# A change to a kernel

A Trainium2 kernel in raw Bass. Each change is traced through the code before it is run; then its result is given, and at the end why.

## The inputs

From the reference program:

~~~python
D_MODEL = 1024
BATCH = 1
SEQ = 256
DEPTH = 1
CTX_LEN = 256
GRID_W = 64
GLA_HEADS = 4
GLA_DK = 128
GLA_DV = 256
GLA_RANK = 16
GLA_TAU = 16.0
GLA_CHUNK = 64
GLA_QK = GLA_HEADS * GLA_DK
GLA_V = GLA_HEADS * GLA_DV
RET_HEADS = 4
RET_DK = 128
RET_DV = 256
RET_CHUNK = 128
RET_QK = RET_HEADS * RET_DK
RET_V = RET_HEADS * RET_DV
ROPE_BASE = 10000.0
N_GROUPS = 4
EXPERTS_PER_GROUP = 8
N_EXPERTS = N_GROUPS * EXPERTS_PER_GROUP
TOP_K = 2
EXPERT_FF = 256
MOE_BLOCK = 128
NORM_EPS = 1e-6
IN_SPLITS = (GLA_QK, GLA_QK, GLA_V, GLA_V, GLA_RANK, GLA_RANK,
             RET_QK, RET_QK, RET_V, RET_V, D_MODEL, D_MODEL)
IN_WIDTH = sum(IN_SPLITS)
HEAD_DIM = 64
ROPE_THETA = 10000.0
EPS = 1e-6
ATTN_SCALE = HEAD_DIM ** -0.5
Q_BLOCK = 128
DSA_HEADS = 8
DSA_Q_RANK = 256
DSA_KV_RANK = 128
IDX_HEADS = 8
IDX_DIM = 64
IDX_SCALE = IDX_HEADS ** -0.5 * IDX_DIM ** -0.5
DSA_TOPK_MAX = 256
NSA_HEADS = 8
NSA_KV_HEADS = 2
NSA_GROUP = NSA_HEADS // NSA_KV_HEADS
CMP_BLOCK = 32
def setup_inputs(seed=0):
    out = dict(first_inputs(seed))
    for name, value in second_inputs(seed + 1).items():
        if name != "x":
            out[name + "_2"] = value
    return out
def setup_inputs(seed=0):
    import zlib
    import numpy as np
    out = dict(_drawn_inputs(seed))
    spreads = {}
    factors = {'b_router_group': 8.0,
     'b_router_expert': 2.759,
     'norm1_g_2': 2.772,
     'dsa_cq_g_2': 3.261,
     'dsa_ckv_g_2': 8.0,
     'idx_k_ln_g_2': 3.867,
     'idx_k_ln_b_2': 4.706,
     'dsa_qn_g_2': 8.0,
     'dsa_kn_g_2': 8.0,
     'nsa_cmp_pe_2': 8.0,
     'nsa_qn_g_2': 8.0,
     'nsa_kn_g_2': 8.0,
     'norm2_g_2': 8.0,
     'mem_norm_g_2': 8.0,
     'xq_norm_g_2': 8.0,
     'xk_norm_g_2': 8.0,
     'norm3_g_2': 9.602}
    for name, (base, spread) in spreads.items():
        noise = np.random.default_rng([zlib.crc32(name.encode()), seed]).standard_normal(out[name].shape)
        drawn = base * np.exp(spread * noise) if base else spread * noise
        out[name] = __import__('jax').numpy.asarray(drawn.astype(out[name].dtype))
    for name, factor in factors.items():
        out[name] = (out[name] * factor).astype(out[name].dtype)
    return out
~~~

## The kernel

This version passes the check below. Parts that the changes do not touch are left out, as marked.

~~~python
import numpy as np
import concourse.bass as bass
from concourse import mybir
from contextlib import ExitStack
F32 = mybir.dt.float32
U32 = mybir.dt.uint32
ALU = mybir.AluOpType
ACT = mybir.ActivationFunctionType
AX = mybir.AxisListType
P = 128
L = 256
NT = L // P
D = 1024
KD = D // P
HEADS, DK, DV = 4, 128, 256
RANK = 16
TAU = 16.0
EPS = 1e-6
# ... lines 19 to 37 left out
TC = TW // KD
# ... lines 39 to 45 left out
    at, where = 0, {}
# ... lines 47 to 54 left out
        at, m = where[name]
# ... lines 56 to 102 left out
    def one(self):
        self.n += 1
        return self.n
# ... lines 106 to 111 left out
    at, where = 0, {}
# ... lines 113 to 118 left out
def plan():
    sums, freed = [], []
    def tile(*names):
        sums.extend(names)
        freed.append(("sum", len(sums)))
# ... lines 124 to 126 left out
    sums.extend(["xkT0", "xkT1"])
    freed.append(("xv", 1))
# ... lines 129 to 153 stand in the diff
    tile("gate0")
    for i in range(8):
        if i < 7:
            sums.append(f"fac{i + 1}")
            tile(f"gate{i + 1}")
# ... lines 159 to 167 stand in the diff
    sums.extend(["g2a", "g2b", "rc"])
    for name in ("mr0", "bg0", "br0", "mg1"):
        pair(name)
    sums.extend(["yt01", "yt00"])
# ... lines 172 to 197 left out
    for p in range(2):
        folded(f"ao{p}")
        freed.extend([(f"ao{p}.3",)] * 2)
    for j in range(2):
        tile(f"xq{j}")
# ... lines 203 to 222 stand in the diff
    colat, ncol = offsets(COLS)
    rowat, nrow = offsets(ROWS)
    st = ExitStack()
    with st:
        def sb(name, shape):
            return st.enter_context(nc.sbuf_tensor(name, shape, F32))
        def sem(name):
            return st.enter_context(nc.semaphore(name))
# ... lines 231 to 250 left out
        hv = sb("hv", [P, 16])
        hr = sb("hr", [P, 16])
        wukv = sb("wukv", [P, 128])
        memkv = sb("memkv", [P, 2048])
# ... lines 255 to 276 left out
        def region(at, *dims):
            n = int(np.prod(dims))
            v = arena[:, at:at + n]
            names = "abcd"[:len(dims)]
            if len(dims) == 1:
                return v
            return v.rearrange("p (%s) -> p %s" % (" ".join(names), " ".join(names)),
                               **{names[k]: dims[k] for k in range(1, len(dims))})
        ident, ones = C("ident"), C("ones")
        hl = hTl[:, :].rearrange("p (k t) -> p k t", k=KD)
        hc = hTc[:, :].rearrange("p (k t) -> p k t", k=KD)
        QK, V, ST, FA, LC, LL, CX, SC, GT = 0, 4096, 8192, 12288, 14336, 16384, 18432, 24576, 25600
# ... lines 289 to 292 left out
        lrT = region(QK + 2048, 512)
        sc32 = region(SC + 512, KD, 32)
        wlr = region(V + 2048, 1024)
# ... lines 296 to 302 stand in the diff
        gv, rv = region(V, NT, HEADS * DV), region(V + 2048, NT, HEADS * DV)
        sg, sr = region(ST, HEADS, 2, DV), region(ST + 2048, HEADS, 2, DV)
        kd_g, kd_r = region(FA, 2, NT, 512), region(LC, 2, NT, 512)
        fac = [region(FA, 2048), region(LC, 2048)]
        gkc, gvc = region(CX, NT, 512), region(CX + 1024, NT, 1024)
        rkc, rvc = region(CX + 3072, NT, 512), region(CX + 4096, NT, 1024)
        folds_l, folds_c = region(ST, 4, 4, P), region(ST + 2048, 4, 4, P)
        parts_l, parts_c = region(SC, 4, 256), region(GT, 4, 256)
# ... lines 311 to 318 left out
        ada2 = region(LL, 4 * TC)
# ... lines 320 to 384 left out
        pair_sum = region(9896, 2, 4)
# ... lines 386 to 391 stand in the diff
        xP = [region(LC + 512 * n, 512) for n in range(XH)]
# ... lines 393 to 395 left out
        ffh = region(LC, 32, L)
        turn_tables = C("decay")[:, 0:1536].rearrange("p (n f i e) -> p n f i e", n=6, f=2, i=NT)
        NSA_Q, DSA_Q, DSA_K, SLC_K, WIN_K, PLAIN = range(6)
        bank = [st.enter_context(nc.psum_tensor(f"bank{k}", [P, 512], F32)) for k in range(8)]
# ... lines 400 to 402 left out
        fsum = region(0, 16, 640)
# ... lines 404 to 410 left out
        rows_in, reload_in, bias_in, nfin_in = sem("rows_in"), sem("reload_in"), sem("bias_in"), sem("nfin_in")
# ... lines 412 to 422 stand in the diff
        head_var, head_root, og_ready = sem("head_var"), sem("head_root"), sem("og_ready")
# ... lines 424 to 441 left out
        raw_ready, raw_act, raw_dve = sem("raw_ready"), sem("raw_act"), sem("raw_dve")
# ... lines 443 to 457 left out
        ff_ready, ffo_done, x_final = sem("ff_ready"), sem("ffo_done"), sem("x_final")
        sig_ready = sem("sig_ready")
        rows_folded, weights_folded, part_ready, part_taken = (
            sem("rows_folded"), sem("weights_folded"), sem("part_ready"), sem("part_taken"))
        act_step, dve_step = sem("act_step"), sem("dve_step")
        TILES = ((0, 128), (128, 384))
        STEPS = 12
        def folded_at(name):
# ... lines 466 to 471 stand in the diff
                at = KV0 + 256 * (kind + 1) + 128 + HD * (p // 2)
# ... lines 473 to 476 left out
        def _(sp):
# ... lines 478 to 523 left out
            with sp.Fori(1, QUADS) as q:
                for h in range(2):
                    for s in range(RING):
# ... lines 527 to 531 left out
                        dst, landed = ((spare[s], spare_loaded[s]), (ring[:, p, :], tile_loaded[p]))[h]
                        sp.dma_start(dst, stream[q * (2 * RING) + (MOE_AT + RING * h + s)]).then_inc(landed, 16)
            sp.wait_ge(over_ready, 1)
            over = sp.value_load(over_i[0:1, 0:1], min_val=0, max_val=1)
            with sp.If(over > 0):
                sp.wait_ge(main.y_ready, 2 * PAIRS)
                with sp.Fori(0, L // CAP - 1) as r:
                    with sp.Fori(0, QUADS) as q:
                        for h in range(2):
                            for s in range(RING):
# ... lines 542 to 546 left out
                                dst, landed = ((spare[s], more_spare[s]), (ring[:, p, :], more_loaded[p]))[h]
                                sp.dma_start(dst, stream[q * (2 * RING) + (MOE_AT + RING * h + s)]).then_inc(landed, 16)
# ... lines 549 to 551 left out
            for b, (i, n) in enumerate(((0, 1), (1, 0), (0, 0), (1, 1))):
                sp.wait_ge(x_final, b + 1)
                sp.dma_start(out[0, P * i:P * i + P, 512 * n:512 * n + 512],
                             hlat[:, i, 512 * n:512 * n + 512]).then_inc(out_done, 16)
# ... lines 556 to 571 stand in the diff
            pool.wait_ge(y_done, 2)
# ... lines 573 to 599 left out
        def _(act):
# ... lines 601 to 604 left out
            def take(name):
                assert NO[name] == taken.n, (name, SUMS[taken.n])
                act.wait_ge(sum_ready, NO[name] + 1)
                return bank[NO[name] % NB]
            def copy(name, dst, func=ACT.Copy, scale=1.0, two=256):
                b = take(name)
                act.activation(dst, b[:, :].rearrange("p (a b) -> p a b", b=two), func, scale=scale).then_inc(sum_taken, 1)
                taken.one()
            def turn_scaled(name, dst, k, gain):
                b = take(name)
                for n in range(2):
                    act.activation(dst[:, 2 * k + n, :], b[:, 256 * n:256 * n + 256], ACT.Copy,
                                   scale=col(gain, 2 * k + n)).then_inc((act_step, sum_taken)[n], 1)
# ... lines 618 to 625 left out
            def row_squares(src, rows, junk=junk):
                for i in rows:
                    act.activation(junk, src[:, i, :], ACT.Square, accum_out=ss[:, i:i + 1]).then_inc(squares, 1)
                    act.wait_ge(squares, sq.one())
            act.wait_ge(cols_in, 16)
            for k in (0, 2):
                act.wait_ge(raw_ready, k + 1)
                for n in range(2):
                    ins = act.activation(mT2[:, 2 * k + n, :], bank[4 + k][:, 256 * n:256 * n + 256], ACT.Copy,
                                         scale=col("mem_norm", 2 * k + n))
# ... lines 636 to 642 stand in the diff
            act.wait_ge(means, 1)
            act.activation(rt[:, 0:2], ms[:, 0:2], ACT.Sqrt).then_inc(roots, 1)
            def copy_rows(name, dst, r):
                b = take(name)
# ... lines 647 to 670 left out
            for k in range(0, KD, 2):
                act.wait_ge(x_ready, k + 1)
                for c, h in ((1, hc), (0, hl)):
                    ins = act.activation(h[:, k, :], bank[(X_AT + k) % NB][:, 256 * (1 - c):256 * (1 - c) + 256], ACT.Identity,
                                         bias=mod1[:, 2 * k + c:2 * k + c + 1],
                                         scale=mod1[:, 16 + 2 * k + c:16 + 2 * k + c + 1])
                ins.then_inc(x_act, 1)
            act.wait_ge(xv_ready, 1)
            for i in range(NT):
                ins = act.activation(vx[:, i, TC:2 * TC], bank[7][:, 256 * i:256 * i + 256], ACT.Copy, scale=rM[:, i:i + 1])
# ... lines 681 to 704 stand in the diff
                for n in range(3):
                    if between and n:
                        between(n)
# ... lines 708 to 718 stand in the diff
            act.wait_ge(sum_taken, taken.n)
            for d in range(2):
                for s in range(2):
# ... lines 722 to 735 stand in the diff
                copy(f"sr{h}", sr[:, h, :, :])
            def decays(h):
                b = take(f"fac{h}")
# ... lines 739 to 743 left out
                act.activation(m[:, 0, :, 0:2], B[:, :, 63:256:128], ACT.Copy, scale=1.0 / TAU).then_inc(act_step, 1)
                step.one()
                act.activation(m[:, 0, 0, 2:3], B[:, 0, 127:128], ACT.Copy, scale=1.0 / TAU).then_inc(act_step, 1)
                step.one()
                act.activation(m[:, 0, 1, 2:3], B[:, 1, 128:129], ACT.Copy, scale=1.0 / TAU).then_inc(act_step, 1)
                act.wait_ge(act_step, step.one())
                act.activation(m[:, 1, :, :], m[:, 0, :, :], ACT.Copy, scale=-1.0).then_inc(act_step, 1)
                act.wait_ge(act_step, step.one())
                for d in range(2):
                    for i in range(2):
                        act.activation(f[:, d, 128 * i:128 * i + 128], B[:, d, 128 * i:128 * i + 128], ACT.Exp,
                                       scale=-1.0 / TAU, bias=m[:, 0, d, i:i + 1]).then_inc(act_step, 1)
                        step.one()
                        act.activation(f[:, d, 256 + 128 * i:384 + 128 * i], B[:, d, 128 * i:128 * i + 128], ACT.Exp,
                                       scale=1.0 / TAU, bias=m[:, 1, d, i:i + 1]).then_inc(act_step, 1)
                        step.one()
                    act.activation(f[:, d, 512:768], B[:, d, :], ACT.Exp, scale=-1.0 / TAU).then_inc(act_step, 1)
# ... lines 761 to 767 left out
                    if d == 0:
                        last.then_inc(act_step, 1)
# ... lines 770 to 778 left out
            for i in range(8):
# ... lines 780 to 783 left out
                if i < 7:
                    if i >= 1:
                        act.wait_ge(values_taken, i)
                    copy(f"gate{i + 1}", gate[(i + 1) % 2], func=ACT.Silu)
                else:
                    preload(ACT.Sqrt)
                    act.wait_ge(head_var, 1)
# ... lines 791 to 797 stand in the diff
                                       ACT.Copy).then_inc((act_step, sum_taken)[g == 3], 1)
                    for _ in range(3):
                        step.one()
                    taken.one()
            hvv = hv[:, :].rearrange("p (h i) -> p h i", h=8)
            def later_rows_scaled(n):
                act.wait_ge(head_var, 2)
                for h in ((0, 1, 2, 3), (4, 5, 6, 7))[n - 1]:
                    act.activation(og[1][:, h, :], og[1][:, h, :], ACT.Copy, scale=hvv[:, h, 1:2]).then_inc(head_root, 1)
            def gates_of(branch, p, between=None):
                s = sig[branch]
                folded(("mg", "mr")[branch] + str(p), [parts_l], [s[:, 0, 0:256]], between)
                act.wait_ge(sum_taken, taken.n)
# ... lines 811 to 816 left out
            for name in ("g1a", "g1b", "mod2"):
                b = take(name)
                if name == "mod2":
                    src = b[:, :].rearrange("p (s n g r) -> p s g n r", s=2, n=2, g=4)[:, :, :, :, 0]
                    dst = mod2[:, :].rearrange("p (s g n) -> p s g n", s=2, g=4)
                    for q in range(2):
                        act.activation(dst[:, q, :, :], src[:, q, :, :], ACT.Copy).then_inc((act_step, sum_taken)[q], 1)
# ... lines 824 to 1147 left out
            raw_turned("ff", 2, hT3, col("norm3", 4))
            raw_turned("ff", 3, hT3, col("norm3", 6))
            half_squares(2)
# ... lines 1151 to 1158 stand in the diff
            t = Count()
            done = Count()
            def tile():
                n = t.n
                pe.wait_ge(tile_loaded[n % RING], 16 * (n // RING + 1))
                t.one()
                return ring[:, n % RING, :].rearrange("p (k n) -> p k n", k=KD)
            def fresh(name):
                n = done.n
                assert NO[name] == n, (name, SUMS[n])
                if n >= NB:
                    pe.wait_ge(sum_taken, n - NB + 1)
                done.one()
                return bank[n % NB]
            def feature_rows(name, w, h):
                b = fresh(name)
                for n in range(2):
                    for k in range(KD):
                        mm = pe.matmul(b[:, 256 * n:256 * n + 256], w[:, k, 128 * n:128 * n + 128], h[:, k, :],
                                       start=(k == 0), stop=(k == KD - 1))
                mm.then_inc(sum_ready, 1)
            def token_rows(name, w, h):
                b = fresh(name)
                for i in range(NT):
                    for k in range(KD):
# ... lines 1184 to 1190 stand in the diff
                    done.one()
                def product(slot, lhs, rhs, start):
                    if start and at + slot >= NB:
                        pe.wait_ge(sum_taken, at + slot - NB + 1)
# ... lines 1195 to 1202 stand in the diff
                product(0, lambda h, f, k: f[:, 3, k, :], w1[:, 4:8, :], True).then_inc(part_ready, 1)
                pe.wait_ge(part_taken, part + 1)
                product(2, lambda h, f, k: h[:, 4 + k, 0:128], w0[:, 4:8, :], False).then_inc(part_ready, 1)
                pe.wait_ge(part_taken, part + 2)
                pe.wait_ge(weights_folded, fold + 1)
                product(0, lambda h, f, k: f[:, 0, k, :], w0[:, 0:4, :], False).then_inc(sum_ready, 1)
                pe.wait_ge(weights_folded, fold + 3)
                product(1, lambda h, f, k: f[:, 1, k, :], w1[:, 4:8, :], True).then_inc(sum_ready, 1)
                pe.wait_ge(part_taken, part + 3)
                product(2, lambda h, f, k: f[:, 2, k, :], w1[:, 0:4, :], True).then_inc(sum_ready, 1)
                pe.wait_ge(weights_folded, fold + 4)
                product(3, lambda h, f, k: h[:, 4 + k, 128:256], w0[:, 4:8, :], True).then_inc(sum_ready, 1)
# ... lines 1215 to 1306 left out
            pe.wait_ge(x_act, 3)
            for k in range(KD):
                pe.wait_ge((x_act, x_dve)[k % 2], k // 2 + 1)
                for j, h in ((0, hc), (1, hl)):
                    mm = pe.matmul(b[32 * j:32 * j + 32, 0:256], w[:, k, 0:32], h[:, k, :],
# ... lines 1312 to 1332 stand in the diff
            pe.wait_ge(consts_in, 16)
            after, before = C("after"), C("before")
            for d in range(2):
                for s in range(2):
# ... lines 1337 to 1339 left out
                    cross = (d == 0 and s == 0) or (d == 1 and s == 1)
                    mm = pe.matmul(b[:, :], tri, la[:, s, d, :], start=True, stop=not cross)
# ... lines 1342 to 1357 stand in the diff
                    b = fresh(f"{name}{h}")
# ... lines 1359 to 1416 left out
            folded("mg0", tile(), tile(), [(hl, folds_h)])
# ... lines 1418 to 1450 left out
            folded("mr0", tile(), tile(), [(hl, folds_h)])
# ... lines 1452 to 1455 left out
            folded("mg1", tile(), tile(), [(hl, folds_h)])
# ... lines 1457 to 1459 left out
            folded("mr1", tile(), tile(), [(hl, folds_h)])
# ... lines 1461 to 1858 left out
            for c in range(4):
# ... lines 1860 to 1862 left out
                        turn_raw(2 + k, bank[4 + 2 * k], bank[5 + 2 * k])
# ... lines 1864 to 1871 stand in the diff
                    mm.then_inc(part_ready, 1)
                return mm
            def ring_of(q):
                n = len(FREED) - 16 + q
# ... lines 1876 to 1882 left out
            def summed_products(q, which):
                w67, w1, w3, w4 = wsum[q % 2]
# ... lines 1885 to 1892 left out
                if 6 in which:
                    product(6, q, fsum[:, q, 384:512], w67[:, 0, :]).then_inc(ffo_done, 1)
# ... lines 1895 to 1914 left out
        def _(dve):
# ... lines 1916 to 1965 left out
            for k in range(1, KD, 2):
# ... lines 1967 to 1971 left out
                ins.then_inc(x_dve, 1)
            dve.tensor_tensor(fcol[:, :], cols_of("norm1"), cols_of("nfin"), ALU.mult).then_inc(fcol_ready, 1)
            def rows_fold(h, f, halves):
                for k, z in halves:
                    W(dve.tensor_tensor(f[:, 0, k:z, :], h[:, k:z, 128:256], h[:, 4 + k:4 + z, 128:256], ALU.add))
                    dve.tensor_tensor(f[:, 2, k:z, :], h[:, k:z, 0:128], h[:, k:z, 128:256], ALU.subtract)
                    W(dve.tensor_tensor(f[:, 1, k:z, :], f[:, 0, k:z, :], h[:, k:z, 0:128], ALU.subtract))
                    ins = dve.tensor_tensor(f[:, 3, k:z, :], h[:, 4 + k:4 + z, 0:128], f[:, 1, k:z, :], ALU.subtract)
                ins.then_inc(rows_folded, 1)
            def weights_fold(name, w0, w1):
                at, part, fold = folded_at(name)
                b11, b21, b12, b22 = w0[:, 0:4, :], w0[:, 4:8, :], w1[:, 0:4, :], w1[:, 4:8, :]
                dve.wait_ge(part_ready, part + 1)
                dve.tensor_tensor(b11, b12, b11, ALU.subtract).then_inc(weights_folded, 1)
                dve.tensor_tensor(b12, b22, b12, ALU.subtract).then_inc(weights_folded, 1)
                dve.wait_ge(part_ready, part + 2)
                dve.wait_ge(weights_folded, fold + 2)
                dve.tensor_tensor(b22, b22, b11, ALU.subtract).then_inc(weights_folded, 1)
                dve.wait_ge(part_ready, part + 3)
                dve.wait_ge(weights_folded, fold + 3)
                dve.tensor_tensor(b21, b22, b21, ALU.subtract).then_inc(weights_folded, 1)
            def ring_tiles(t):
                return [ring[:, (t + n) % RING, :].rearrange("p (k n) -> p k n", k=KD) for n in range(2)]
            def part_banks(at, c):
                return [bank[4 * c + (at + slot) % NB][:, 0:256] for slot in range(4)]
# ... lines 1997 to 2002 stand in the diff
                dve.wait_ge(sum_ready, at + 1)
                dve.wait_ge(part_taken, part + 2)
                for c, p in enumerate(parts):
                    b = part_banks(at, c)
                    S(dve.tensor_tensor(p[:, 1, :], b[0], p[:, 1, :], ALU.subtract))
                    step.one()
                dve.wait_ge(sum_ready, at + 2)
                for c, p in enumerate(parts):
                    b = part_banks(at, c)
                    S(dve.tensor_tensor(p[:, 2, :], b[1], p[:, 0, :], ALU.add))
# ... lines 2013 to 2019 stand in the diff
                    S(dve.tensor_tensor(p[:, 0, :], part_banks(at, c)[2], p[:, 2, :], ALU.add))
# ... lines 2021 to 2034 stand in the diff
            def settle():
                dve.wait_ge(dve_step, step.n)
            def block_of(v, at):
# ... lines 2038 to 2053 stand in the diff
                for s in range(2):
# ... lines 2055 to 2062 stand in the diff
                    dve.tensor_tensor(kd_r[:, d, s, :].rearrange("p (h k) -> p h k", h=HEADS),
                                      rkc[:, s, :].rearrange("p (h k) -> p h k", h=HEADS),
                                      kdec[:, d, s, :].unsqueeze(2).broadcast_to([P, HEADS, DK]),
# ... lines 2066 to 2071 stand in the diff
                q2 = gq[:, h, :].unsqueeze(1).broadcast_to([P, 2, L])
                k2 = gk[:, h, :].unsqueeze(1).broadcast_to([P, 2, L])
# ... lines 2074 to 2076 left out
                for d in range(2):
                    far, near = (128, 0) if d == 0 else (0, 128)
                    dve.tensor_tensor(F[:, d, 768:896], F[:, d, 768:896], gq[:, h, far:far + 128], ALU.mult).then_inc(dve_step, 1)
# ... lines 2080 to 2086 left out
            def ret_factors(i):
# ... lines 2088 to 2094 left out
                dve.tensor_tensor(rqk[:, h, :, :], rqk[:, h, :, :], cs, ALU.mult).then_inc(dve_step, 1)
# ... lines 2096 to 2110 left out
            for i in range(8):
# ... lines 2112 to 2130 left out
                for j in range(NT):
# ... lines 2132 to 2134 left out
                    dve.bn_aggr(mvv[:, i, j, :], stats[:, 6 * j:6 * j + 6]).then_inc(dve_step, 1)
# ... lines 2136 to 2148 left out
                if i == 3:
                    rows_fold(hl, folds_h, ((0, 4),))
# ... lines 2151 to 2162 stand in the diff
            def earlier_rows_scaled(*heads):
                for h in heads:
                    dve.tensor_scalar(og[0][:, h, :], og[0][:, h, :], hvv[:, h, 0:1], None, ALU.mult).then_inc(og_ready, 1)
# ... lines 2166 to 2168 left out
            weights_fold("mg0", *branch_tiles("mg0"))
# ... lines 2170 to 2191 left out
                    folded("mg1", branch_tiles("mg1"), [parts_l], [block_of(sig[0], 0)])
# ... lines 2193 to 2745 left out
            def weight_sums(q):
                n = len(FREED) - 16 + q
                w = ring[:, n % RING, :].rearrange("p (k n) -> p k n", k=2)
                w67, w1, w3, w4 = wsum[q % 2]
                dve.wait_ge(tile_loaded[n % RING], 16 * (n // RING + 1))
                if q >= 2:
                    dve.wait_ge(ffo_done, q - 1)
                dve.tensor_tensor(w3, w[:, 0, 512:1024], w[:, 1, 512:1024], ALU.subtract)
# ... lines 2754 to 2770 stand in the diff
            def contribute(m, i, n, sign, final=False):
# ... lines 2772 to 2800 left out
def column_tile(w, at, width=TC):
    t = np.zeros((P, KD, TC), w.dtype)
    t[:, :, :width] = w[:, at:at + width].reshape(KD, P, width).transpose(1, 0, 2)
    return t.reshape(P, TW)
def row_tile(w, at):
    return w[at:at + 256].reshape(2, P, 1024).transpose(1, 0, 2).reshape(P, TW)
def stream_of(a):
    ada, win = a["w_ada"][0], a["w_in"][0]
    s = [column_tile(a["w_xk_2"][0], 256 * j) for j in range(2)]
# ... lines 2810 to 2821 stand in the diff
        if i < 7:
            s.append(gate_tiles[i + 1])
# ... lines 2824 to 2826 left out
        for w, at in ((win, mga), (win, mga + 1024), (a["w_branch_gla"][0], 0), (a["w_branch_ret"][0], 0)):
# ... lines 2828 to 2833 left out
    at = 0
# ... lines 2835 to 2867 left out
    bias = np.concatenate([ba[2048:3072], ba[5120:6144], a["norm_final"]])
    cvec = np.stack([cl(a["c"][0]), cl(a["c_ctx"])], 2).reshape(P, KD * 2)
    wlr = np.zeros((65, 2048), np.float32)
    for own in range(2):
# ... lines 2872 to 2891 left out
~~~

## The check

Each version is built for the chip and then run in the instruction-level simulator with its race detector on. The run must end, and the outputs must be finite and agree with the reference within bounds. A version can fail by a data race, a semaphore race, a deadlock, NaN or inf, wrong values, a read of memory that it has not written, or a refusal by the build. The simulator fills memory that was never written with NaN and refuses most reads of bytes that still belong to an earlier tile.

## Change 1, to the kernel above

~~~diff
--- before.py
+++ after.py
@@ -129,25 +129,16 @@
     tile("lr")
     def folded(name):
         sums.extend(f"{name}.{n}" for n in range(4))
-    for i, name in enumerate(("gk0", "gq0", "gk1", "gq1")):
-        sums.extend([f"z{i}0", f"z{i}1"])
-        tile(name)
-        if name[1] == "k":
-            freed[-1] = ("gkc.3",)
-    folded("gkc")
-    for p in range(2):
-        folded(f"gv{p}")
-        freed.extend([(f"gv{p}.3",)] * 2)
+    def pair(name):
+        folded(name)
+        freed.extend([(f"{name}.3",)] * 2)
+    tile("gq0")
+    tile("gq1")
+    for name in ("gk", "gv0", "gv1"):
+        pair(name)
     sums.extend(f"e{d}{s}" for d in range(2) for s in range(2))
-    for j in range(2):
-        tile(f"rk{j}")
-        freed[-1] = ("rkc.3",)
-    folded("rkc")
-    for p in range(2):
-        folded(f"rv{p}")
-        freed.extend([(f"rv{p}.3",)] * 2)
-    for j in range(2):
-        tile(f"rq{j}")
+    for name in ("rk", "rv0", "rv1", "rq"):
+        pair(name)
     sums.extend(f"sg{h}" for h in range(HEADS))
     sums.extend(f"sr{h}" for h in range(HEADS))
     sums.append("fac0")
@@ -159,9 +150,6 @@
         if i in AD_AT:
             sums.append(f"ad{AD_AT[i]}")
             freed.extend([("sum", len(sums))] * 4)
-    def pair(name):
-        folded(name)
-        freed.extend([(f"{name}.3",)] * 2)
     pair("mg0")
     sums.extend(["g1a", "g1b", "mod2"])
     sums.extend(f"ot{k}" for k in range(8))
@@ -203,20 +191,24 @@
         sums.append(f"xqT{j}")
     for j in range(2):
         tile(f"xp{j}0", f"xp{j}1")
-    for j in range(16):
+    for j in range(2):
         tile(f"ff{j}")
+    for p in range(1, 8):
+        pair(f"fp{p}")
     freed.extend(("ffo", j + 1) for j in range(16))
     freed = [f if len(f) == 2 else ("sum", sums.index(f[0]) + 1) for f in freed]
     return sums, freed, moe_at, moe_sums
 SUMS, FREED, MOE_AT, MOE_SUMS = plan()
 NO = {name: n for n, name in enumerate(SUMS)}
-FOLDED_ROWS = {"gkc": 1, "gv0": 2, "gv1": 2, "rkc": 2, "rv0": 2, "rv1": 2, "mg0": 3, "mr0": 3, "mg1": 3, "mr1": 3,
+FOLDED_ROWS = {"rq": 2, "gk": 2, "gv0": 2, "gv1": 2, "rk": 2, "rv0": 2, "rv1": 2, "mg0": 3, "mr0": 3, "mg1": 3, "mr1": 3,
                "bg0": 4, "bg1": 4, "br0": 5, "br1": 5, "ao0": 7, "ao1": 7}
+FOLDED_ROWS.update((f"fp{p}", 8) for p in range(1, 8))
 FOLDED = [name[:-2] for name in SUMS if name.endswith(".0")]
 X_AT = NO["xkT1"] + 1
 BRANCH_PAIRS = ("mg0", "mr0", "bg0", "br0", "mg1", "mr1", "bg1", "br1")
 RAW = {"xk": (0, 0, 0), "rt": (4, 2, 2), "pj": (8, 5, 7), "xq": (12, 7, 9), "ff": (16, 11, 13)}
 ADA_AT = len(FREED) + MOE_RING
+FF_AT = len(FREED) - 16 - 16
 AO_AT = len(FREED) - 16 - 16 - 2 - 2 - 4
 def program(nc, stream, cdram, coldram, rowdram, biasdram, x, ctxt, cvec, wlr_d, wr_d, mem, wukv_d, out):
     where, nconst = const_layout()
@@ -296,7 +288,7 @@
         wlr_own = region(V + 3072, 1024)
         ada1 = [hTl[:, :], hTc[:, :], region(V + 2048, TW), region(ST, TW),
                 region(LL, TW), region(LL + TW, TW), region(LL + 2 * TW, TW), region(LL + 3 * TW, TW)]
-        spt = region(FA, 2, 512)
+        spt = region(FA, 2, 2, 512)
         la = region(LC, 4, 2, HEADS * DK)
         gq, gk = region(QK, HEADS, L), region(QK + 1024, HEADS, L)
         rqk = region(QK + 2048, HEADS, 2, L)
@@ -386,6 +378,7 @@
         PCT = region(FA, 16, P)
         oT2 = region(2048, KD, L)
         folds_o, parts_o = region(LC, 4, 4, P), region(LC + 2048, 4, 256)
+        folds_f, parts_f = memkv[:, :].rearrange("p (f k t) -> p f k t", f=4, k=4), region(25088, 4, 256)
         xn3 = region(4608, NT, D)
         hT3 = region(FA, KD, L)
         qx, qxT = region(22528, NT, 512), region(23552, XH, L)
@@ -412,11 +405,12 @@
         sum_ready, sum_taken = sem("sum_ready"), sem("sum_taken")
         ada_ready, rows_ready, adaT_ready, mod_ready = sem("ada_ready"), sem("rows_ready"), sem("adaT_ready"), sem("mod_ready")
         ada_in, xv_ready = [sem("ada_low_in"), sem("ada_high_in")], sem("xv_ready")
-        x_ready, x_act, x_dve, sc_zero = sem("x_ready"), sem("x_act"), sem("x_dve"), sem("sc_zero")
+        x_ready, x_act, x_dve = sem("x_ready"), sem("x_act"), sem("x_dve")
         own_in, r_ready = sem("own_in"), sem("r_ready")
         sc_ready = sem("sc_ready")
         squares, means, roots, normed = sem("squares"), sem("means"), sem("roots"), sem("normed")
-        lr_ones, rows_zero = sem("lr_ones"), sem("rows_zero")
+        cleared = sem("cleared")
+        z_ready, z_read, z_taken = sem("z_ready"), sem("z_read"), sem("z_taken")
         la_ready, ctxk_ready = sem("la_ready"), sem("ctxk_ready")
         factors, scores, scores_taken, values, values_taken = (
             sem("factors"), sem("scores"), sem("scores_taken"), sem("values"), sem("values_taken"))
@@ -466,6 +460,12 @@
             return NO[name + ".0"], 3 * FOLDED.index(name), 4 * FOLDED.index(name)
         def turn_no(m):
             return m + (m >= 6) + (m >= 7)
+        def ff_block(p):
+            return lambda i, n: ffh[:, 4 * p + 2 * n:4 * p + 2 * n + 2, 128 * i:128 * i + 128]
+        def head_block(v):
+            return lambda i, n: v[:, 2 * n:2 * n + 2, 128 * i:128 * i + 128]
+        def halves(b):
+            return b.rearrange("p (n t) -> p n t", n=2)
         def pair_step(s):
             if s < H2:
                 p, kind = divmod(s, 2)
@@ -556,16 +556,16 @@
             sp.wait_ge(out_done, 64)
         @block.gpsimd
         def _(pool):
-            pool.memset(sc32, 0.0).then_inc(sc_zero, 1)
+            pool.memset(sc32, 0.0).then_inc(cleared, 1)
             pool.wait_ge(squares, 2)
             pool.wait_ge(raw_ready, 4)
-            pool.memset(lrT[64:65, :], 1.0).then_inc(lr_ones, 1)
+            pool.memset(lrT[64:65, :], 1.0).then_inc(cleared, 1)
             pool.wait_ge(adaT_ready, 2)
             pool.dma_start(wr[:, :], wr_d).then_inc(small_in, 16)
             pool.dma_start(wukv[:, :], wukv_d).then_inc(small_in, 16)
             pool.dma_start(rows[:, :], rowdram.partition_broadcast(P)).then_inc(rows_in, 16)
             pool.wait_ge(sum_ready, NO["fac3"] + 1)
-            pool.memset(ada2, 0.0).then_inc(rows_zero, 1)
+            pool.memset(ada2, 0.0).then_inc(cleared, 1)
             pool.wait_ge(values, 8)
             pool.dma_start(hlat, x.rearrange("b (i p) d -> p (b i) d", p=P)).then_inc(reload_in, 16)
             pool.dma_start(region(V, 2048), biasdram[0:2048].partition_broadcast(P)).then_inc(bias_in, 16)
@@ -636,7 +636,7 @@
                 ins.then_inc(raw_act, 1)
             act.wait_ge(cv_in, 16)
             act.activation(sc[:, :], cv[:, :], ACT.Silu).then_inc(sc_ready, 1)
-            act.wait_ge(sc_zero, 1)
+            act.wait_ge(cleared, 1)
             act.activation(sc32[:, :, 0:2], cv[:, :].rearrange("p (k c) -> p k c", c=2), ACT.Silu).then_inc(sc_ready, 1)
             preload(ACT.Sqrt)
             row_squares(memx, (0, 1), junk0)
@@ -681,24 +681,6 @@
             b = take("lr")
             act.activation(lrT[0:64, 0:256], b[0:64, 0:256], ACT.Copy).then_inc(sum_taken, 1)
             taken.one()
-            for i in range(4):
-                if i:
-                    act.wait_ge(la_ready, 2 * i)
-                for d in range(2):
-                    b = take(f"z{i}{d}")
-                    act.activation(spt[:, d, :], b[:, :], ACT.Abs).then_inc(act_step, 1)
-                    act.wait_ge(act_step, step.one())
-                    act.activation(la[:, i, d, :], b[:, :], ACT.Relu, scale=-1.0).then_inc(sum_taken, 1)
-                    taken.one()
-                act.activation(spt, spt, ACT.Exp, scale=-1.0).then_inc(act_step, 1)
-                act.wait_ge(act_step, step.one())
-                act.activation(spt, spt, ACT.Ln, bias=1.0).then_inc(act_step, 1)
-                step.one()
-                j = i // 2
-                if i % 2 == 0:
-                    copy(f"gk{j}", gk[:, 2 * j:2 * j + 2, :])
-                else:
-                    copy(f"gq{j}", gq[:, 2 * j:2 * j + 2, :], scale=DK ** -0.5)
             def folded(name, parts, firsts, between=None):
                 at, part, _ = folded_at(name)
                 act.wait_ge(sum_taken, at)
@@ -708,11 +690,27 @@
                     act.wait_ge(part_ready, part + n + 1)
                     for c, (p, first) in enumerate(zip(parts, firsts)):
                         b = bank[4 * c + (at + (2, 0, 2)[n]) % NB][:, 0:256]
+                        if n == 2 and len(first.shape) == 3:
+                            b = halves(b)
                         ins = act.activation((p[:, 0, :], p[:, 1, :], first)[n], b, ACT.Copy)
                     ins.then_inc(part_taken, 1)
                 for _ in range(4):
                     taken.one()
-            folded("gkc", [parts_c], [gkc[:, 0, 0:256]])
+            def softplus(g):
+                if g:
+                    act.wait_ge(la_ready, 4)
+                for n in range(4):
+                    act.wait_ge(z_ready, 4 * g + n + 1)
+                    act.activation(spt[:, n // 2, n % 2, :], bank[4 + n][:, :], ACT.Abs).then_inc(z_read, 1)
+                act.wait_ge(z_read, 4 * g + 4)
+                act.activation(spt, spt, ACT.Exp, scale=-1.0).then_inc(act_step, 1)
+                act.wait_ge(act_step, step.one())
+                act.activation(spt, spt, ACT.Ln, bias=1.0).then_inc(act_step, 1)
+                step.one()
+            for g in range(2):
+                softplus(g)
+                copy(f"gq{g}", gq[:, 2 * g:2 * g + 2, :])
+            folded("gk", [parts_l, parts_c], [head_block(gk)(0, 0), gkc[:, 0, 0:256]])
             for p in range(2):
                 folded(f"gv{p}", [parts_l, parts_c], [v[:, 0, 512 * p:512 * p + 256] for v in (gv, gvc)])
             act.wait_ge(la_ready, 8)
@@ -722,14 +720,11 @@
                     b = take(f"e{d}{s}")
                     act.activation(kd_g[:, d, s, :], b[:, :], ACT.Exp, scale=-1.0 / TAU).then_inc(sum_taken, 1)
                     taken.one()
-            for j in range(2):
-                copy(f"rk{j}", rqk[:, 2 * j:2 * j + 2, 1, :])
-            folded("rkc", [parts_c], [rkc[:, 0, 0:256]])
+            folded("rk", [parts_l, parts_c], [head_block(rqk[:, :, 1, :])(0, 0), rkc[:, 0, 0:256]])
             for p in range(2):
                 folded(f"rv{p}", [parts_l, parts_c], [v[:, 0, 512 * p:512 * p + 256] for v in (rv, rvc)])
+            folded("rq", [parts_l], [head_block(rqk[:, :, 0, :])(0, 0)])
             act.wait_ge(sum_taken, taken.n)
-            for j in range(2):
-                copy(f"rq{j}", rqk[:, 2 * j:2 * j + 2, 0, :])
             for h in range(HEADS):
                 copy(f"sg{h}", sg[:, h, :, :])
             for h in range(HEADS):
@@ -791,7 +786,7 @@
                     act.activation(hr[:, :], hv[:, :], ACT.Sqrt).then_inc(head_root, 1)
                 if i in AD_AT:
                     m = AD_AT[i]
-                    act.wait_ge(rows_zero, 1)
+                    act.wait_ge(cleared, 3)
                     b = take(f"ad{m}")
                     for g in range(4):
                         act.activation(ada2[32 * g:32 * g + 1, TC * m:TC * m + TC], b[32 * g:32 * g + 1, 0:TC],
@@ -1151,8 +1146,15 @@
             half_squares(3)
             act.wait_ge(means, 7)
             act.activation(rt[:, 0:2], ms[:, 0:2], ACT.Sqrt).then_inc(roots, 1)
-            for j in range(16):
+            for j in range(2):
                 copy(f"ff{j}", ffh[:, 2 * j:2 * j + 2, :], func=ACT.Relu)
+            for p in range(1, 8):
+                folded(f"fp{p}", [parts_f], [ff_block(p)(0, 0)])
+                act.wait_ge(sum_taken, NO[f"fp{p}.3"] + 1)
+                f = ffh[:, 4 * p:4 * p + 4, :]
+                act.activation(f, f, ACT.Relu).then_inc(act_step, 1)
+                act.wait_ge(act_step, step.one())
+                act.activation(f, f, ACT.Square).then_inc(ff_ready, 1)
             assert taken.n == len(SUMS)
         @block.tensor
         def _(pe):
@@ -1184,7 +1186,7 @@
                         mm = pe.matmul(b[:, 256 * i:256 * i + 256], h[:, k, 128 * i:128 * i + 128], w[:, k, :],
                                        start=(k == 0), stop=(k == KD - 1))
                 mm.then_inc(sum_ready, 1)
-            def folded(name, w0, w1, acts):
+            def folded(name, w0, w1, acts, features=False):
                 at, part, fold = folded_at(name)
                 assert at == done.n
                 for _ in range(4):
@@ -1195,8 +1197,13 @@
                     for c, source in enumerate(acts):
                         b = bank[4 * c + (at + slot) % NB][:, 0:256]
                         for k in range(4):
-                            mm = pe.matmul(b, lhs(*source, k), rhs[:, k, :], start=(start and k == 0), stop=(k == 3),
-                                           skip_group_check=True)
+                            if features and c == 0:
+                                for n in range(2):
+                                    mm = pe.matmul(b[:, 128 * n:128 * n + 128], rhs[:, k, 128 * n:128 * n + 128], lhs(*source, k),
+                                                   start=(start and k == 0 and n == 0), stop=(k == 3), skip_group_check=True)
+                            else:
+                                mm = pe.matmul(b, lhs(*source, k), rhs[:, k, :], start=(start and k == 0), stop=(k == 3),
+                                               skip_group_check=True)
                     return mm
                 product(2, lambda h, f, k: h[:, k, 0:128], w0[:, 0:4, :], True).then_inc(part_ready, 1)
                 pe.wait_ge(rows_folded, FOLDED_ROWS[name])
@@ -1312,21 +1319,22 @@
                                    start=(k == 0), stop=(k == KD - 1), skip_group_check=True)
             mm.then_inc(sum_ready, 1)
             pe.wait_ge(own_in, 32)
-            pe.wait_ge(lr_ones, 1)
+            pe.wait_ge(cleared, 2)
             pe.wait_ge(sum_taken, NO["lr"] + 1)
-            key_tiles = []
-            for i in range(4):
-                for d in range(2):
-                    b = fresh(f"z{i}{d}")
-                    own = (wlr, wlr_own)[i // 2]
-                    pe.matmul(b[:, :], lrT[0:65, 128 * (i % 2):128 * (i % 2) + 128], own[0:65, 512 * d:512 * d + 512],
-                              start=True, stop=True).then_inc(sum_ready, 1)
-                w = tile()
-                feature_rows(("gk0", "gq0", "gk1", "gq1")[i], w, hl)
-                if i % 2 == 0:
-                    key_tiles.append(w)
             latents, context = (hl, folds_l), (hc, folds_c)
-            folded("gkc", *key_tiles, [context])
+            for g in range(2):
+                for n in range(4):
+                    i, d = divmod(4 * g + n, 2)
+                    own = (wlr, wlr_own)[g]
+                    if g:
+                        pe.wait_ge(z_read, n + 1)
+                        pe.wait_ge(z_taken, n + 1)
+                    pe.matmul(bank[4 + n][:, :], lrT[0:65, 128 * (i % 2):128 * (i % 2) + 128],
+                              own[0:65, 512 * d:512 * d + 512], start=True, stop=True).then_inc(z_ready, 1)
+                feature_rows(f"gq{g}", tile(), hl)
+            pe.wait_ge(z_read, 8)
+            pe.wait_ge(z_taken, 8)
+            folded("gk", tile(), tile(), [latents, context], features=True)
             for p in range(2):
                 folded(f"gv{p}", tile(), tile(), [latents, context])
             pe.wait_ge(la_ready, 8)
@@ -1342,16 +1350,10 @@
                     if cross:
                         mm = pe.matmul(b[:, :], ones, la[:, other, d, :], start=False, stop=True)
                     mm.then_inc(sum_ready, 1)
-            key_tiles = []
-            for j in range(2):
-                w = tile()
-                feature_rows(f"rk{j}", w, hl)
-                key_tiles.append(w)
-            folded("rkc", *key_tiles, [context])
+            folded("rk", tile(), tile(), [latents, context], features=True)
             for p in range(2):
                 folded(f"rv{p}", tile(), tile(), [latents, context])
-            for j in range(2):
-                feature_rows(f"rq{j}", tile(), hl)
+            folded("rq", tile(), tile(), [latents], features=True)
             for name, kd, v, n in (("sg", kd_g, gvc, 4), ("sr", kd_r, rvc, 8)):
                 pe.wait_ge(ctxk_ready, n)
                 for h in range(HEADS):
@@ -1864,8 +1866,9 @@
                 raw_turned("ff", c)
                 mm = feature_chunk(b, w, hT3, c)
             mm.then_inc(sum_ready, 1)
-            for j in range(1, 16):
-                feature_rows(f"ff{j}", tile(), hT3)
+            feature_rows("ff1", tile(), hT3)
+            for p in range(1, 8):
+                folded(f"fp{p}", tile(), tile(), [(hT3, folds_f)], features=True)
             def product(m, q, lhs, rhs):
                 mm = pe.matmul(prod[m][:, :], lhs, rhs, start=(q == 0), stop=(q == 15))
                 if q == 15 and m != 6:
@@ -1997,6 +2000,8 @@
             def folded(name, tiles, parts, dsts):
                 weights_fold(name, *tiles)
                 blocks_summed(name, parts, dsts)
+            def like(v, d):
+                return halves(v) if len(d.shape) == 3 else v
             def blocks_summed(name, parts, dsts, between=None):
                 at, part, fold = folded_at(name)
                 dve.wait_ge(sum_taken, at)
@@ -2013,7 +2018,8 @@
                     step.one()
                 settle()
                 for c, (p, dst) in enumerate(zip(parts, dsts)):
-                    ins = dve.tensor_tensor(dst(0, 1), part_banks(at, c)[0], p[:, 2, :], ALU.add)
+                    d = dst(0, 1)
+                    ins = dve.tensor_tensor(d, like(part_banks(at, c)[0], d), like(p[:, 2, :], d), ALU.add)
                 ins.then_inc(sum_taken, 1)
                 dve.wait_ge(sum_ready, at + 3)
                 for c, p in enumerate(parts):
@@ -2021,14 +2027,16 @@
                     step.one()
                 settle()
                 for c, (p, dst) in enumerate(zip(parts, dsts)):
-                    ins = dve.tensor_tensor(dst(1, 1), p[:, 1, :], p[:, 0, :], ALU.add)
+                    d = dst(1, 1)
+                    ins = dve.tensor_tensor(d, like(p[:, 1, :], d), like(p[:, 0, :], d), ALU.add)
                 ins.then_inc(sum_taken, 2)
                 if between:
                     dve.wait_ge(sum_taken, at + 3)
                     between()
                 dve.wait_ge(sum_ready, at + 4)
                 for c, (p, dst) in enumerate(zip(parts, dsts)):
-                    ins = dve.tensor_tensor(dst(1, 0), p[:, 0, :], part_banks(at, c)[3], ALU.subtract)
+                    d = dst(1, 0)
+                    ins = dve.tensor_tensor(d, like(p[:, 0, :], d), like(part_banks(at, c)[3], d), ALU.subtract)
                 ins.then_inc(sum_taken, 1)
             def S(ins):
                 return ins.then_inc(dve_step, 1)
@@ -2038,16 +2046,26 @@
                 return lambda i, n: v[:, i, at + 256 * n:at + 256 * n + 256]
             dve.wait_ge(x_act, 4)
             dve.wait_ge(x_dve, 4)
+            rows_fold(hl, folds_l, ((0, 4),))
+            def gates_begun(g):
+                for n in range(4):
+                    i, d = divmod(4 * g + n, 2)
+                    dve.wait_ge(z_ready, 4 * g + n + 1)
+                    dve.tensor_scalar(la[:, i, d, :], bank[4 + n][:, :], -1.0, 0.0, ALU.mult, ALU.max).then_inc(z_taken, 1)
+            def gates_added(g):
+                dve.wait_ge(z_taken, 4 * g + 4)
+                dve.wait_ge(act_step, 2 * g + 2)
+                for n in range(4):
+                    i, d = divmod(4 * g + n, 2)
+                    dve.tensor_tensor(la[:, i, d, :], la[:, i, d, :], spt[:, n // 2, d, :], ALU.add).then_inc(la_ready, 1)
+            first = 5
+            gates_begun(0)
             rows_fold(hc, folds_c, ((0, 4),))
-            for n in range(8):
-                i, d = divmod(n, 2)
-                dve.wait_ge(sum_taken, NO[f"z{i}{d}"] + 1)
-                dve.wait_ge(act_step, 4 * i + 4)
-                dve.tensor_tensor(la[:, i, d, :], la[:, i, d, :], spt[:, n % 2, :], ALU.add).then_inc(la_ready, 1)
-                if n == 3:
-                    rows_fold(hl, folds_l, ((0, 4),))
-            first = 5
-            folded("gkc", [ring_tiles(first)[0], ring_tiles(first + 2)[0]], [parts_c], [block_of(gkc, 0)])
+            gates_added(0)
+            gates_begun(1)
+            weights_fold("gk", *ring_tiles(first + 2))
+            gates_added(1)
+            blocks_summed("gk", [parts_l, parts_c], [head_block(gk), block_of(gkc, 0)])
             for p in range(2):
                 folded(f"gv{p}", ring_tiles(first + 4 + 2 * p), [parts_l, parts_c], [block_of(gv, 512 * p), block_of(gvc, 512 * p)])
             for d in range(2):
@@ -2055,8 +2073,8 @@
                     dve.wait_ge(sum_taken, NO[f"e{d}{s}"] + 1)
                     dve.tensor_tensor(kd_g[:, d, s, :], kd_g[:, d, s, :], gkc[:, s, :], ALU.mult).then_inc(ctxk_ready, 1)
             dve.wait_ge(consts_in, 16)
-            folded("rkc", ring_tiles(first + 8), [parts_c], [block_of(rkc, 0)])
-            dve.wait_ge(sum_taken, NO["rkc.3"] + 1)
+            folded("rk", ring_tiles(first + 8), [parts_l, parts_c], [head_block(rqk[:, :, 1, :]), block_of(rkc, 0)])
+            dve.wait_ge(sum_taken, NO["rk.3"] + 1)
             kdec = C("kdec").rearrange("p (d s h) -> p d s h", d=2, s=2)
             for d in range(2):
                 for s in range(2):
@@ -2066,6 +2084,7 @@
                                       ALU.mult).then_inc(ctxk_ready, 1)
             for p in range(2):
                 folded(f"rv{p}", ring_tiles(first + 10 + 2 * p), [parts_l, parts_c], [block_of(rv, 512 * p), block_of(rvc, 512 * p)])
+            folded("rq", ring_tiles(first + 14), [parts_l], [head_block(rqk[:, :, 0, :])])
             def gla_factors(h):
                 dve.wait_ge(sum_taken, NO[f"fac{h}"] + 1)
                 F = fac[h % 2].rearrange("p (d s) -> p d s", d=2)
@@ -2151,12 +2170,11 @@
             dve.wait_ge(values_taken, 8)
             hvv = hv[:, :].rearrange("p (h i) -> p h i", h=8)
             dve.tensor_tensor(hvv[:, 0:4, :], mvv[:, 0:4, :, 0], mvv[:, 0:4, :, 0], ALU.mult).then_inc(dve_step, 1)
+            step.one()
+            dve.tensor_scalar(hvv[:, 4:8, :], mvv[:, 4:8, :, 1], EPS, None, ALU.add).then_inc(dve_step, 1)
             dve.wait_ge(dve_step, step.one())
-            dve.tensor_tensor(hvv[:, 0:4, :], hvv[:, 0:4, :], mvv[:, 0:4, :, 1], ALU.add).then_inc(dve_step, 1)
-            dve.wait_ge(dve_step, step.one())
-            dve.tensor_copy(hvv[:, 4:8, :], mvv[:, 4:8, :, 1]).then_inc(dve_step, 1)
-            dve.wait_ge(dve_step, step.one())
-            dve.tensor_scalar(hv[:, :], hv[:, :], EPS, None, ALU.add).then_inc(head_var, 1)
+            dve.scalar_tensor_tensor(hvv[:, 0:4, :], hvv[:, 0:4, :], EPS * DK, mvv[:, 0:4, :, 1],
+                                     ALU.add, ALU.add).then_inc(head_var, 1)
             dve.wait_ge(head_root, 1)
             dve.reciprocal(hv[:, :], hr[:, :]).then_inc(head_var, 1)
             dve.wait_ge(head_var, 2)
@@ -2754,17 +2772,29 @@
                 dve.tensor_tensor(w4, w[:, 1, 0:512], w[:, 0, 0:512], ALU.subtract)
                 dve.tensor_tensor(w1, w[:, 0, 0:512], w[:, 1, 512:1024], ALU.add)
                 dve.tensor_tensor(w67, w[:, :, 0:512], w[:, :, 512:1024], ALU.add).then_inc(weights_folded, 1)
-            for j in range(16):
+            def squares_summed(p):
+                f = ffh[:, 4 * p:4 * p + 4, :].rearrange("p (j n) t -> p j n t", j=2)
+                s = fsum[:, 2 * p:2 * p + 2, :]
+                dve.wait_ge(ff_ready, p + 2)
+                dve.tensor_tensor(s[:, :, 0:256], f[:, :, 0, :], f[:, :, 1, :], ALU.add)
+                dve.tensor_tensor(s[:, :, 256:384], f[:, :, 0, 0:128], f[:, :, 1, 128:256], ALU.add)
+                dve.tensor_tensor(s[:, :, 384:512], f[:, :, 0, 128:256], f[:, :, 0, 0:128], ALU.subtract)
+                dve.tensor_tensor(s[:, :, 512:640], f[:, :, 1, 0:128], f[:, :, 1, 128:256], ALU.subtract).then_inc(rows_folded, 2)
+            dve.wait_ge(raw_act, RAW["ff"][1] + 4)
+            dve.wait_ge(raw_dve, RAW["ff"][2] + 4)
+            rows_fold(hT3, folds_f, ((0, 4),))
+            for j in range(2):
                 dve.wait_ge(sum_taken, NO[f"ff{j}"] + 1)
                 f = ffh[:, 2 * j:2 * j + 2, :]
                 dve.tensor_tensor(f, f, f, ALU.mult).then_inc(ff_ready, 1)
-                dve.wait_ge(ff_ready, j + 1)
-                dve.tensor_tensor(fsum[:, j, 0:256], f[:, 0, :], f[:, 1, :], ALU.add)
-                dve.tensor_tensor(fsum[:, j, 256:384], f[:, 0, 0:128], f[:, 1, 128:256], ALU.add)
-                dve.tensor_tensor(fsum[:, j, 384:512], f[:, 0, 128:256], f[:, 0, 0:128], ALU.subtract)
-                dve.tensor_tensor(fsum[:, j, 512:640], f[:, 1, 0:128], f[:, 1, 128:256], ALU.subtract).then_inc(rows_folded, 1)
-                if j >= 14:
-                    weight_sums(j - 14)
+            for p in range(1, 8):
+                weights_fold(f"fp{p}", *ring_tiles(FF_AT + 2 * p))
+                squares_summed(p - 1)
+                blocks_summed(f"fp{p}", [parts_f], [ff_block(p)])
+                if p == 7:
+                    weight_sums(0)
+                    weight_sums(1)
+                    squares_summed(7)
             for q in range(2, 16):
                 weight_sums(q)
             last = {}
@@ -2810,12 +2840,8 @@
     s += [column_tile(a["w_xv_2"][0], 256 * j) for j in range(2)]
     s.append(column_tile(win, 3072, 32))
     gqa, gka, gva, gga, rqa, rka, rva, rga, mga = 0, 512, 1024, 2048, 3104, 3616, 4128, 5152, 6176
-    for j in range(2):
-        s += [column_tile(win, gka + 256 * j), column_tile(win, gqa + 256 * j)]
-    s += [column_tile(win, gva + 256 * j) for j in range(4)]
-    s += [column_tile(win, rka + 256 * j) for j in range(2)]
-    s += [column_tile(win, rva + 256 * j) for j in range(4)]
-    s += [column_tile(win, rqa + 256 * j) for j in range(2)]
+    for at, n in ((gqa, 2), (gka, 2), (gva, 4), (rka, 2), (rva, 4), (rqa, 2)):
+        s += [column_tile(win, at + 256 * j) for j in range(n)]
     gate_tiles = [column_tile(win, gga + 256 * i if i < 4 else rga + 256 * (i - 4)) for i in range(8)]
     s.append(gate_tiles[0])
     for i in range(8):
~~~

### Trace

1. The hunks, in order.
- `plan()`: `z*`, `gk0/1`, `gkc`, `rk*`, `rq*` go. The sums become `gq0`, `gq1` and pairs `gk`, `gv*`, `rk`, `rv*`, `rq`; `ff0`, `ff1`, then pairs `fp1..fp7`.
- `FOLDED_ROWS` gains `rq`, `gk`, `rk` (2) and `fp*` (8); `FF_AT` is new.
- `spt` grows to `region(FA, 2, 2, 512)`; `folds_f` views `memkv`; `parts_f` is `region(25088, 4, 256)`.
- `sc_zero`, `lr_ones`, `rows_zero` merge into `cleared`; `z_ready`, `z_read`, `z_taken` are new.
- Helpers `ff_block`, `head_block`, `halves`.
- Pool: three memsets increment `cleared`.
- ScalarE: `softplus(g)` reads `bank[4 + n]`; the `gq` scale goes; folded `gk`, `rk`, `rq`, `fp`; Relu and Square on `ffh`.
- TensorE: `features=True` products; z matmuls into `bank[4..7]`.
- VectorE: `like`, `gates_begun` (reads `bank[4 + n]`), `gates_added`, `EPS * DK`, `squares_summed`, `rows_fold(hT3, ...)`.
- `stream_of`: new tile order.

2. The z banks, every access.
- TensorE: `pe.matmul(bank[4 + n][:, :], ...).then_inc(z_ready, 1)`, n = 0..3, g = 0, 1. `z_ready` runs 1..4, then 5..8.
- ScalarE: `act.wait_ge(z_ready, 4 * g + n + 1)`, then `act.activation(spt[...], bank[4 + n][:, :], ACT.Abs).then_inc(z_read, 1)`.
- VectorE: `dve.wait_ge(z_ready, 4 * g + n + 1)`, then `dve.tensor_scalar(la[:, i, d, :], bank[4 + n][:, :], -1.0, 0.0, ...).then_inc(z_taken, 1)`.

The old code read each z bank twice on ScalarE alone: Abs, `act.wait_ge(act_step, ...)`, then Relu. The Relu read has moved to VectorE.

3. Does anything order the two readers of one bank? By trip:
- g=0, n=0: bank 4. Both wait `z_ready >= 1`.
- g=0, n=3: bank 7. Both wait `z_ready >= 4`.
- g=1, n=0: bank 4. ScalarE waits `la_ready >= 4` and `z_ready >= 5`; VectorE waits `z_ready >= 5` after `gates_added(0)`.
- g=1, n=3: bank 7. Both wait `z_ready >= 8`.

`z_read` is waited on by ScalarE itself (`4 * g + 4`) and by TensorE; `gates_begun` never waits on it. `z_taken` is waited on by TensorE and by `gates_added`; `softplus` never waits on it. Before `gates_begun(0)` the last VectorE waits, apart from its own `dve_step`, are on `x_act >= 4` and `x_dve >= 4`, which precede the z matmuls. For g=1, `la_ready >= 4` puts the Abs after `gates_added(0)`, and `gates_begun(1)` follows that same call on VectorE, so both reads of bank 4 are released at nearly the same point. Each read spans 128 partitions and 512 columns, so all four quadrants are shared.

4. Is a read beside a read a fault? The Trainium skill, "PSUM — Partial Sum Buffer", states that two engines on one bank and quadrant at once raise a collision error, and it names a ScalarE read with a VectorE read among the measured pairs; colliding readers mostly receive wrong data. The same page warns that PSUM has to be guarded by bank and quadrant. The pair in step 3 is unordered on all eight trips, first on bank 4 at g=0.

5. TensorE against the readers of banks 4..7. For g=1 the rewrite of `bank[4 + n]` waits `z_read >= n + 1` and `z_taken >= n + 1`. Each semaphore has one incrementing engine, with the increment on the reading instruction. `folded("gk", ...)` with c=1 writes banks 4..7 only after `z_read >= 8` and `z_taken >= 8`. At g=0, the earlier ScalarE read of `bank[7]` (`vx`) precedes the `lr` copy, and `pe.wait_ge(sum_taken, NO["lr"] + 1)` stands ahead of the matmuls. `gq0` uses `bank[n % NB]`; `NB` is defined in lines left out.

6. `spt`, `la` and `act_step`. `spt` is 2·2·512 = 2048 floats from `FA` = 12288 and ends at 14336 = `LC`, where `la` begins: no overlap. Abs fills `spt[:, n // 2, n % 2, :]` for all four n before Exp, ordered by `z_read >= 4g + 4`. `gates_added` reads `spt[:, n // 2, d, :]` with d = n % 2, the same slot. It waits `act_step >= 2g + 2`. The old constant `4 * i + 4` matched four increments per i from zero, so the count starts at zero here; Exp and Ln give 2 after g=0 and 4 after g=1. The overwrite of `spt` at g=1 sits behind `la_ready >= 4`.

7. A cycle around `gk`? `weights_fold("gk")` comes before `gates_added(1)` and needs `part_ready` up to part+3. TensorE's third product waits `part_taken >= part + 1`, given by ScalarE's `folded("gk")`, after `softplus(1)` and `copy("gq1")`. These need `la_ready >= 4` and `z_ready >= 8`, both already reachable. `rows_folded >= 2` comes from the two `rows_fold` calls earlier on VectorE. The chain runs forward.

8. `cleared`. Increments: `sc32`, `lrT`, `ada2`; waits 1, 2, 3. Can the second memset meet the wait for 1? It follows `pool.wait_ge(squares, 2)`, and `squares` rises in `row_squares(memx, ...)`, after `act.wait_ge(cleared, 1)`. The third follows `sum_ready >= NO["fac3"] + 1`, which TensorE reaches only after `pe.wait_ge(cleared, 2)`. Each wait has one possible set of increments.

9. `features` products. `start` is set only at k=0, n=0. That matmul clears the written-bits of the whole bank; n=1 at k=0 finds clear bits in columns 128..255 and overwrites; k ≥ 1 accumulates. This is the idiom for groups in disjoint columns on the PSUM page cited above. With `start=False` both halves add onto bits set by the earlier product in that slot. The output half n holds features 128n.., matching `halves` and `head_block`'s `[P, 2, 128]`. Each `like` instruction has at most one PSUM input.

10. Ring indices. With `first = 5`: `gq` 5, 6; `gk` 7, 8 = `first + 2`; `gv` 9..12; `rk` 13, 14; `rv` 15..18; `rq` 19, 20 = `first + 14`. `stream_of` has this order. The tail frees 2 + 14 = 16 tiles, so `FF_AT + 2p` names pair p and `AO_AT` holds.

11. Feed-forward counts. `ff_ready` gets 1, 2 from VectorE, then p + 2 from Square of `fp{p}`. `squares_summed(0)` waits 2 and `squares_summed(7)` waits 9 = 2 + 7. `rows_folded` is 8 after `rows_fold(hT3, ...)`, then rises by 2 per call; the base of the down-projection's waits therefore moves by one, and those waits are in lines left out. `parts_f` covers 25088..26112, clear of `qxT`, which starts at 23552; some of its other tenants are left out.

12. The scale. Unscaled `gq` multiplies the GLA output by √DK and its mean square by DK, so `EPS * DK` keeps the normalised value. The first `head_var` increment follows `dve.wait_ge(dve_step, step.one())`, covering both earlier writes.

13. Weighing. The unordered ScalarE and VectorE reads of `bank[4 + n]` come first, early in the run, and no printed wait orders them on any schedule. The shifted `rows_folded` base is late and undecided. The forecast is a PSUM bank conflict reported as a race at `gates_begun(0)` against `softplus(0)`.

Verdict before the run: it fails with a data race (chance of passing: 12 in 100).

### Result

The version failed with a data race.

~~~text
PsumBankConflict: PSUM bank conflict (core 0): Activation READ(bank4) and the earlier DVE READ(bank4) both use PSUM bank 4, partitions 0-31, and nothing orders them: the earlier instruction is DVE instruction #34 and engine Activation is only synchronized with DVE instructions through #28.
Prior Instruction I-8198 : DVE TensorScalarPtr wait:S[z_ready]>=1 out=[dt.float32@arena_set+14336:[[26624, 128], [1, 512]]] in=[dt.float32@bank4_set:[[512, 128], [1, 512]], -1, 0] op0=AluOpType.mult reverse0=False op1=AluOpType.max reverse1=False apply_transpose=False is_tensor_scalar_addr=False is_scalar_tensor_tensor=False is_tensor_tensor_scan=False negate_second_output=False  update:S[z_taken]++1
Current Instruction I-717 : ACT Activation wait:S[z_ready]>=1 out=[dt.float32@arena_set+12288:[[26624, 128], [1, 512]]] in=[dt.float32@bank4_set:[[512, 128], [1, 512]], 0, 1, 0] func=ActivationFunctionType.Abs  update:S[z_read]++1
~~~

## Trying a fix

Step 3 found this fault. The message's DVE `TensorScalarPtr` is the n=0, g=0 read in `gates_begun`, its Activation the `Abs` in `softplus(0)`: both carry only `z_ready >= 1` and share bank 4. `z_read`, already raised by each `Abs`, can order all eight pairs.

~~~diff
--- before.py
+++ after.py
@@ -2051,5 +2051,5 @@
                 for n in range(4):
                     i, d = divmod(4 * g + n, 2)
-                    dve.wait_ge(z_ready, 4 * g + n + 1)
+                    dve.wait_ge(z_read, 4 * g + n + 1)
                     dve.tensor_scalar(la[:, i, d, :], bank[4 + n][:, :], -1.0, 0.0, ALU.mult, ALU.max).then_inc(z_taken, 1)
             def gates_added(g):
~~~

Each VectorE read now follows the `Abs` of the same bank, and through it the matmul, for counts 1 to 8. No cycle appears: at g=1 `Abs` needs `la_ready >= 4`, supplied by `gates_added(0)` ahead of `gates_begun(1)`. TensorE still rewrites after both reads. The remaining risk lies in what the early stop hid, likely the arena tenants of `parts_f` and the larger `spt`, so passing is probable but not certain. Chance of passing: 76 in 100.

The patched version passed the check.

The run confirms that waiting on `z_read` orders each VectorE read of `bank[4 + n]` behind the `Abs` of that bank; the patched version was not run on a chip. This cures the fault. It gives up the overlap of the two reads of one bank, while different banks may still be read side by side. The forecast's worry over hidden arena tenants, a guess at left-out lines, did not come true in the simulator.

## Why change 1 failed

The deciding rule is in the Trainium skill, "PSUM — Partial Sum Buffer": two engines must not access one bank and quadrant at once, reads against reads included. Before the change Abs and Relu both ran on ScalarE, in that order, so no second engine read the z sums from PSUM. The kernel would be harmed on a chip when the reads overlap: that page reports a collision error and mostly wrong data for a ScalarE read with a VectorE read (not run here).

The trace in hindsight. Steps 3 and 4 decided the case, and the run failed where step 13 forecast it. Steps 5 (`NB`) and 11 (the down-projection's waits on `rows_folded`, the end of `qxT`, which depends on `XH`, and other tenants of `parts_f`) left points open on left-out lines; step 6 inferred the start of `act_step` from the old constant. The failing run settles none of these. The patched version leaves those lines unchanged and passes, so in the simulator they cause no fault.

To carry over. When one of two accesses to the same bank and quadrant of PSUM moves to another engine, even if both are reads, check that the two are ordered against each other, not only against the matmul: a shared wait on the producer's semaphore releases both at once.
